# A change to a kernel

A Trainium2 kernel in raw Bass. Each change is traced through the code before it is run; then its result is given, and at the end why.

## The inputs

From the reference program:

~~~python
D_MODEL = 1024
BATCH = 1
SEQ = 512
DEPTH = 1
CHUNK = 64
GMLP_BLOCK = 128
GMLP_GROUPS = 8
GMLP_WIDTH = D_MODEL
GMLP_GROUP_WIDTH = GMLP_WIDTH // GMLP_GROUPS
HEAD_DIM = 64
N_HEADS = D_MODEL // HEAD_DIM
N_KV_HEADS = 4
WINDOW = 128
WINDOW_CHUNKS = WINDOW // CHUNK
ATTN_WIDTH = N_HEADS * HEAD_DIM
KV_WIDTH = N_KV_HEADS * HEAD_DIM
IN_SPLITS = (GMLP_WIDTH, GMLP_WIDTH, ATTN_WIDTH, KV_WIDTH, KV_WIDTH, D_MODEL, D_MODEL)
IN_WIDTH = sum(IN_SPLITS)
N_GROUPS = 4
EXPERTS_PER_GROUP = 8
N_EXPERTS = N_GROUPS * EXPERTS_PER_GROUP
TOP_K = 2
D_EXPERT = D_MODEL // 2
EPS = 1e-6
NEG_INF = -1e30
kernel_name = "hybrid_gmlp_swa_hmoe_block"
_drawn_inputs = setup_inputs
def setup_inputs(seed: int = 0) -> dict:
    key = jax.random.key(seed)
    ks = jax.random.split(key, 24)
    f32 = jnp.float32
    L = DEPTH
    def nrm(k, shape, scale):
        return jax.random.normal(k, shape, f32) * scale
    return {
        "x": nrm(ks[0], (BATCH, SEQ, D_MODEL), 1.0),
        "norm_mix_g": 1.0 + nrm(ks[1], (L, D_MODEL), 0.02),
        "w_in": nrm(ks[2], (L, D_MODEL, IN_WIDTH), D_MODEL ** -0.5),
        "gate_bias": nrm(ks[3], (L, 2 * D_MODEL), 0.1),
        "gmlp_ln_g": 1.0 + nrm(ks[4], (L, GMLP_WIDTH), 0.02),
        "gmlp_ln_b": nrm(ks[5], (L, GMLP_WIDTH), 0.02),
        "gmlp_w_s": nrm(ks[6], (L, GMLP_GROUPS, GMLP_BLOCK, GMLP_BLOCK), 0.5 * GMLP_BLOCK ** -0.5),
        "gmlp_b_s": 1.0 + nrm(ks[7], (L, GMLP_GROUPS, GMLP_BLOCK), 0.1),
        "attn_sinks": nrm(ks[8], (L, N_HEADS), 0.5),
        "w_branch_a": nrm(ks[9], (L, GMLP_WIDTH, D_MODEL), GMLP_WIDTH ** -0.5),
        "w_branch_b": nrm(ks[10], (L, ATTN_WIDTH, D_MODEL), ATTN_WIDTH ** -0.5),
        "w_out": nrm(ks[11], (L, D_MODEL, D_MODEL), D_MODEL ** -0.5),
        "norm_ffn_g": 1.0 + nrm(ks[12], (L, D_MODEL), 0.02),
        "w_router_group": nrm(ks[13], (L, D_MODEL, N_GROUPS), D_MODEL ** -0.5),
        "b_router_group": nrm(ks[14], (L, N_GROUPS), 0.01),
        "w_router_expert": nrm(ks[15], (L, D_MODEL, N_EXPERTS), D_MODEL ** -0.5),
        "b_router_expert": nrm(ks[16], (L, N_EXPERTS), 0.01),
        "w_gate": nrm(ks[17], (L, N_EXPERTS, D_MODEL, D_EXPERT), D_MODEL ** -0.5),
        "w_up": nrm(ks[18], (L, N_EXPERTS, D_MODEL, D_EXPERT), D_MODEL ** -0.5),
        "w_down": nrm(ks[19], (L, N_EXPERTS, D_EXPERT, D_MODEL), D_EXPERT ** -0.5),
        "norm_final_g": 1.0 + nrm(ks[20], (D_MODEL,), 0.02),
    }
def setup_inputs(seed=0):
    import zlib
    import numpy as np
    out = dict(_drawn_inputs(seed))
    spreads = {}
    factors = {'gmlp_ln_g': 3.913,
     'gmlp_ln_b': 4.912,
     'attn_sinks': 3.509,
     'b_router_group': 4.166,
     'b_router_expert': 3.314,
     'norm_final_g': 2.95}
    for name, (base, spread) in spreads.items():
        noise = np.random.default_rng([zlib.crc32(name.encode()), seed]).standard_normal(out[name].shape)
        drawn = base * np.exp(spread * noise) if base else spread * noise
        out[name] = __import__('jax').numpy.asarray(drawn.astype(out[name].dtype))
    for name, factor in factors.items():
        out[name] = (out[name] * factor).astype(out[name].dtype)
    return out
~~~

## The kernel

This version passes the check below. Parts that the changes do not touch are left out, as marked.

~~~python
from contextlib import ExitStack
import numpy as np
import concourse.bass as bass
from concourse import mybir
F32 = mybir.dt.float32
F32R = mybir.dt.float32r
BF16 = mybir.dt.bfloat16
I32 = mybir.dt.int32
ALU = mybir.AluOpType
ACT = mybir.ActivationFunctionType
AX = mybir.AxisListType
# ... lines 12 to 17 stand in the diff
                b_router_group, w_router_expert, b_router_expert, w_gate, w_up, w_down,
                norm_final_g, out):
    _, SEQ, D = x.shape
    TT = SEQ // P
    KT = D // P
    GROUPS = gmlp_w_s.shape[1]
    H = attn_sinks.shape[1]
    KVW = (w_in.shape[2] - 5 * D) // 2
    HD = D // H
    KVH = KVW // HD
    REP = H // KVH
    BAND = P + HD
    NG = w_router_group.shape[2]
    NE = w_router_expert.shape[2]
    EPG = NE // NG
    DE = w_gate.shape[3]
    FT = DE // P
    ROWS = 64
# ... lines 36 to 38 left out
    MAX_OV = SEQ // ROWS - 1
    NR = NG + NE
# ... lines 41 to 43 left out
    base = -(-nc.sbuf_base // 64) * 64
    def at(name, shape, dt, kb):
        return nc.alloc_sbuf_tensor_at(name, shape, dt, offset=base + int(kb * KB))
# ... lines 47 to 67 left out
    mgT_hi = at("mgT_hi", [P, KT, SEQ], F32R, 96)
    mgT_lo = at("mgT_lo", [P, KT, SEQ], F32R, 112)
# ... lines 70 to 79 left out
    gbuf = [at(f"gbuf{b}", [P, SEQ], F32, 214 + 2 * b) for b in range(2)]
    vec_rows = at("vec_rows", [3 * KT, P], F32, 214)
    ident = at("ident", [P, P], F32, 218)
    small = at("small", [P, 204], F32, 218.5)
    ones_row = at("ones_row", [1, P], F32, 219.3125)
    W = [at(f"W{u}", [P, 8 * DE], F32, 16 * u) for u in range(6)]
# ... lines 86 to 101 stand in the diff
    onehot = at("onehot", [P, TT, P], BF16, 206)
    weight_a = at("weight_a", [P, TT, P], F32, 128)
    weight_b = at("weight_b", [P, TT, P], F32, 130)
# ... lines 105 to 111 stand in the diff
        taken[0] += n
        assert taken[0] <= 204
        return small[:, taken[0] - n:taken[0]]
    mix_g, gate_b, sinks = col(KT), col(2 * KT), col(H)
    mean_sq, rstd, root_work = col(TT), col(TT), col(TT)
    ln_stats, ln_mv = col(TT * 12), col(TT * 2)
# ... lines 118 to 139 stand in the diff
    ov_expert = at("ov_expert", [1, OV_TILES], I32, 199.625)
    ov_count = at("ov_count", [1, 1], I32, 199.6875)
    ctx = ExitStack()
    with ctx:
        bank = [ctx.enter_context(nc.psum_tensor(f"bank{i}", [P, 512], F32)) for i in range(8)]
        def sem(name):
            return ctx.enter_context(nc.semaphore(name))
# ... lines 147 to 189 left out
        ZV, Q, KVA, ZU, GA, GB, WO = 0, 4, 8, 10, 14, 22, 30
        UNITS = len(units)
# ... lines 192 to 194 left out
        x_loaded, x_reloaded = sem("x_loaded"), sem("x_reloaded")
        consts_loaded, late_loaded = sem("consts_loaded"), sem("late_loaded")
        unit_loaded = [sem("unit_loaded0"), sem("unit_loaded1")]
        hi_split, lo_split = sem("hi_split"), sem("lo_split")
        half_used = sem("half_used")
        ident_made, iota_made, route_iotas_made = sem("ident_made"), sem("iota_made"), sem("route_iotas_made")
# ... lines 201 to 204 left out
        dve_tile_done, gate_used = sem("dve_tile_done"), sem("gate_used")
        wsT_psum, wsT_ready, ln_ready = sem("wsT_psum"), sem("wsT_ready"), sem("ln_ready")
        va_psum, va_ready = sem("va_psum"), sem("va_ready")
        sv_done, sp_ready = sem("sv_done"), sem("sp_ready")
        alibi_ready, scores_done, scores_read, negmax_ready = (
            sem(n) for n in ("alibi_ready", "scores_done", "scores_read", "negmax_ready"))
        exp_done, probs_ready, turned, probsT_ready = (
            sem(n) for n in ("exp_done", "probs_ready", "turned", "probsT_ready"))
# ... lines 213 to 220 stand in the diff
            sem(n) for n in ("logitsT_done", "logitsT_ready", "logits_turned"))
        route_sub, route_exp, picked_ready, ranks_done, routed = (
            sem(n) for n in ("route_sub", "route_exp", "picked_ready", "ranks_done", "routed"))
        w_loaded = [sem(f"w_loaded{u}") for u in range(6)]
        row_step, onehot_ready = sem("row_step"), sem("onehot_ready")
        pack_done, pack_a, pack_b = sem("pack_done"), sem("pack_a"), sem("pack_b")
        gate_done, up_done, silu_ready, rows_ready, rows_turned, actT_ready = (
            sem(n) for n in ("gate_done", "up_done", "silu_ready", "rows_ready", "rows_turned", "actT_ready"))
        y_left, y_right, y_hi_ready, y_lo_ready = (sem(n) for n in ("y_left", "y_right", "y_hi_ready", "y_lo_ready"))
        weights_turned, row_weight_ready, onehotT_ready = (
# ... lines 231 to 236 stand in the diff
                if c % 2 == 0:
                    eng.wait_ge(half_used, c // 2 + 1)
# ... lines 239 to 242 left out
            elif c < WO:
# ... lines 244 to 251 left out
        SPREAD_BANKS = ((0, 1, 2, 3), (4, 7, 0, 1))
# ... lines 253 to 257 left out
        def _(sp):
# ... lines 259 to 306 left out
            for t in range(TT):
                sp.wait_ge(result_ready, t + 1)
                sp.dma_start(out[0, t * P:(t + 1) * P, :], result[:, t, :]).then_inc(out_stored, 16)
            sp.wait_ge(out_stored, 16 * TT)
        @block.gpsimd
        def _(pool):
            pool.memset(ident[:, :], 0.0).then_inc(ident_made, 1)
            pool.wait_ge(ident_made, 1)
            pool.affine_select(out=ident[:, :], in_=ident[:, :], compare_op=ALU.not_equal, fill=1.0, base=0,
# ... lines 316 to 322 stand in the diff
                      allow_small_or_imprecise_dtypes=True).then_inc(route_iotas_made, 1)
            pool.iota(first_row[:, :], pattern=[[ROWS, NE]], base=0, channel_multiplier=0,
# ... lines 325 to 334 stand in the diff
            pe.wait_ge(consts_loaded, 16 * 7)
            pe.transpose(bank[7][:, 0:3 * KT], vec_rows[:, :], ident[0:3 * KT, 0:3 * KT]).then_inc(vecs_psum, 1)
            pe.wait_ge(normed, TT)
            for k in range(KT):
                if k >= 4:
                    pe.wait_ge(xg_ready, k - 3)
                for t in range(TT):
                    mm = pe.transpose(bank[k % 4][:, t * P:(t + 1) * P], xn_tok[:, t, k * P:(k + 1) * P], ident[:, :])
                mm.then_inc(xnT_psum, 1)
            def three(dst, hi_w, lo_w, hi_x, lo_x, start, stop):
# ... lines 345 to 355 stand in the diff
                        pe.wait_ge(act_tile_read, 2 * c - 3 + t)
                    if c >= WO and kh == 0 and c >= WO + 2:
                        pe.wait_ge(h_ready, 2 * (c - WO) - 3 + t)
                    for k in range(WIDE):
                        kk = kh * WIDE + k
                        ts = slice(t * P, (t + 1) * P)
                        dst = bank[t][:, :]
                        first, last = (kh == 0 and k == 0), (kh == 1 and k == WIDE - 1)
                        pe.matmul(dst, xT_hi[:, kk, ts], w_h[:, k, :], start=first, stop=False)
                        pe.matmul(dst, xT_hi[:, kk, ts], w_l[:, k, :], start=False, stop=False)
                        mm = pe.matmul(dst, xT_lo[:, kk, ts], w_h[:, k, :], start=False, stop=last)
                    if kh == 1:
                        mm.then_inc(done, 1)
                if kh == 0:
                    mm.then_inc(half_used, 1)
            def tall_tile(c, m, dst, xT_hi, xT_lo, done):
# ... lines 372 to 376 left out
                for k in range(KT):
                    mm = three(dst, w_h[:, k, ms], w_l[:, k, ms], xT_hi[:, k, :], xT_lo[:, k, :],
# ... lines 379 to 436 left out
            for c in range(ZU, GA):
                for m in range(2):
# ... lines 439 to 451 left out
                    for b in range(TT):
                        mm = pe.matmul(bank[2][:, b * P:(b + 1) * P], v_tok[:, b, g * P:(g + 1) * P], wsT[:, g, :],
# ... lines 454 to 468 left out
            for u in range(4):
                for m in range(2):
                    act_tile(GB + 2 * u, m, 36 + 2 * u + m)
                for m in range(2):
                    if u == 0 and m == 0:
                        pe.wait_ge(att_ready, STEPS // 2)
                    d = 8 + 2 * u + m
                    pe.wait_ge(gate_used, 8 + d - 1)
# ... lines 477 to 512 stand in the diff
                for c in range(KT):
                    for t in range(TT):
                        for j in range(3):
                            mm = pe.matmul(bank[2 + c // 4][:, (c % 4) * P:(c % 4 + 1) * P],
                                           hn_part[j][:, t, c, :], onehot[:, t, :],
                                           start=(t == 0 and j == 0), stop=(t == TT - 1 and j == 2))
                    if c % 4 == 3:
                        mm.then_inc(pack_done, 1)
            def project(i, u, dst, done):
                for s in range(2):
                    pe.wait_ge(w_loaded[u + s], 16 * i + 16)
                for c in range(KT):
# ... lines 525 to 528 left out
                    for s in range(2):
                        mm = pe.matmul(dst[s * ROWS:(s + 1) * ROWS, :], packT[:, c, s * ROWS:(s + 1) * ROWS],
                                       W[u + s][:, c * DE:(c + 1) * DE], start=(c == 0), stop=(c == KT - 1))
                mm.then_inc(done, 1)
            def expert_pair(i):
                project(i, 0, bank[0], gate_done)
                project(i, 2, bank[1], up_done)
                for t in range(TT):
                    mm = pe.transpose(bank[7][:, t * P:(t + 1) * P], weight_a[:, t, :], ident[:, :])
                mm.then_inc(weights_turned, 1)
                pe.wait_ge(rows_ready, i + 1)
                for c in range(FT):
                    mm = pe.transpose(bank[4][:, c * P:(c + 1) * P], act_rows[:, c, :], ident[:, :])
                mm.then_inc(rows_turned, 1)
                pe.wait_ge(actT_ready, i + 1)
                for n, done in enumerate((y_left, y_right)):
                    pe.wait_ge(w_loaded[4 + n], 32 * i + 32)
                    for c in range(FT):
                        for s in range(2):
                            mm = pe.matmul(bank[5 + n][s * ROWS:(s + 1) * ROWS, :], actT[:, c, s * ROWS:(s + 1) * ROWS],
# ... lines 549 to 552 left out
                for n in range(2):
                    pe.wait_ge(y_lo_ready, 2 * i + n + 1)
                    for t in range(TT):
                        if n == 1 and t >= 2:
                            pe.wait_ge(h_added, 8 * i + t - 1)
                        dst = bank[SPREAD_BANKS[n][t]][:, :]
                        pe.matmul(dst, onehotT[:, t * P:(t + 1) * P], y_hi[:, n * 512:(n + 1) * 512], start=True, stop=False)
                        pe.matmul(dst, onehotT[:, t * P:(t + 1) * P], y_lo[:, n * 512:(n + 1) * 512],
                                  start=False, stop=True).then_inc(spread_done, 1)
                pe.wait_ge(h_added, 8 * i + TT)
# ... lines 563 to 569 stand in the diff
            with pe.If(n_over > 0):
# ... lines 571 to 573 left out
        def _(act):
            consts = [(vec_rows[0:KT, :], norm_mix_g[0].rearrange("(k p) -> k p", p=P)),
                      (vec_rows[KT:3 * KT, :], gate_bias[0].rearrange("(k p) -> k p", p=P)),
                      (sinks, attn_sinks[0].partition_broadcast(P)),
# ... lines 578 to 584 left out
            for t in range(TT):
                act.activation(xn_tok[:, t, :], x_tok[:, t, :], ACT.Square, scale=float(D) ** -0.5,
                               accum_out=mean_sq[:, t:t + 1]).then_inc(square_summed, 1)
# ... lines 588 to 595 left out
            def start_unit(c):
                if c + 1 < UNITS:
                    split_hi(c + 1)
# ... lines 599 to 633 left out
            for c in range(Q, ZU):
                start_unit(c)
                for m in range(2):
# ... lines 637 to 640 left out
                    dst = qT[:, j, :] if j < 8 else kT[:, j - 8, :] if j < 10 else vaT[:, j - 10, :]
# ... lines 642 to 658 left out
            for u in range(4):
                start_unit(GB + 2 * u)
                for m in range(2):
                    j = 2 * u + m
                    gate_tile(36 + j, ACT.Tanh, bias=gate_b[:, KT + j:KT + j + 1], scale=0.5)
                start_unit(GB + 2 * u + 1)
            act.wait_ge(merged_ready, KT)
            act.dma_start(h_tok[:, :, :], x[0].rearrange("(t p) d -> p t d", p=P)).then_inc(x_reloaded, 16)
# ... lines 667 to 703 stand in the diff
                act.activation(actT[:, :, :], bank[4][:, :].rearrange("p (c q) -> p c q", c=FT),
                               ACT.Copy).then_inc(actT_ready, 1)
                act.wait_ge(row_weight_ready, i + 1)
                for n, done in enumerate((y_left, y_right)):
# ... lines 708 to 716 stand in the diff
            n_over = act.value_load(ov_count[0:1, 0:1], min_val=0, max_val=OV_TILES)
            with act.If(n_over > 0):
                with act.Fori(PAIRS, PAIRS + OV_PAIRS) as i:
# ... lines 720 to 727 stand in the diff
            steps = [0]
            def then(instruction):
                instruction.then_inc(dve_step, 1)
                steps[0] += 1
                dve.wait_ge(dve_step, steps[0])
            def inverse_root(y, value):
                then(dve.tensor_scalar(value, value, EPS, None, ALU.add))
                then(dve.tensor_scalar(y.bitcast(I32), value.bitcast(I32), -0.5, float(0x5F3759DF), ALU.mult, ALU.add))
                for _ in range(4):
                    work = root_work[:, 0:y.shape[1]]
# ... lines 738 to 763 left out
            def start_unit(c):
                if c + 1 < UNITS:
                    split_lo(c + 1)
            def make_alibi():
# ... lines 768 to 774 left out
                for h in range(H):
                    last = dve.scalar_tensor_tensor(out=alibi[:, h, :], in0=dist[:, :], scalar=-slopes[h],
# ... lines 777 to 794 left out
            def attention_slot(s):
# ... lines 796 to 805 left out
                if s < STEPS:
# ... lines 807 to 814 left out
                    for r in range(0, REP, 2):
                        last = dve.scalar_tensor_tensor(
# ... lines 817 to 885 left out
            for u in range(4):
                start_unit(GB + 2 * u)
                start_unit(GB + 2 * u + 1)
                for m in range(2):
# ... lines 890 to 892 left out
                    dve.wait_ge(merged_ready, j)
                    dve.scalar_tensor_tensor(out=merged[:, :], in0=gbuf[j % 2][:, :], scalar=1.0, in1=bank[2 + j % 2][:, :],
                                             op0=ALU.add, op1=ALU.mult).then_inc(gate_used, 1)
                    dve.wait_ge(gate_used, 16 + j + 1)
                    then(dve.tensor_tensor(merged[:, :], merged[:, :], branch_a[:, j, :], ALU.add))
                    then(dve.tensor_scalar(mgT_hi[:, j, :], merged[:, :], 0.5, None, ALU.mult))
# ... lines 899 to 964 stand in the diff
                                          op0=ALU.mult, op1=ALU.add))
            then(dve.tensor_reduce(v2, em[:, :, :], AX.X, ALU.max))
            dve.tensor_tensor(gap, v2, v1, ALU.subtract).then_inc(route_sub, 1)
# ... lines 968 to 998 stand in the diff
            def make_onehot(i):
                for t in range(TT):
                    for weights, row, w in ((weight_a, row_first, w_first), (weight_b, row_second, w_second)):
                        dve.tensor_scalar(weights[:, t, :], row_iota[:, :], row[:, t:t + 1], w[:, t:t + 1],
                                          ALU.is_equal, ALU.mult).then_inc(row_step, 1)
                dve.wait_ge(row_step, 10 * i + 8)
                dve.tensor_tensor(weight_a[:, :, :], weight_a[:, :, :], weight_b[:, :, :], ALU.add).then_inc(row_step, 1)
                dve.wait_ge(row_step, 10 * i + 9)
                dve.tensor_scalar(onehot[:, :, :], weight_a[:, :, :], 0.0, None, ALU.is_gt).then_inc(onehot_ready, 1)
                dve.tensor_scalar(row_first, row_first, -float(P), None, ALU.add)
                dve.tensor_scalar(row_second, row_second, -float(P), None, ALU.add).then_inc(row_step, 1)
                dve.wait_ge(row_step, 10 * i + 10)
            def copy_pack(i):
# ... lines 1012 to 1025 stand in the diff
                                  silu_g[:, :].rearrange("q (p c) -> q p c", c=FT),
                                  bank[1][:, :].rearrange("q (p c) -> q p c", c=FT), ALU.mult).then_inc(rows_ready, 1)
                dve.wait_ge(weights_turned, i + 1)
                dve.tensor_reduce(row_weight, bank[7][:, :], AX.X, ALU.add).then_inc(row_weight_ready, 1)
                dve.tensor_scalar(onehotT[:, :], bank[7][:, :], 0.0, None, ALU.is_gt).then_inc(onehotT_ready, 1)
                make_onehot(i + 1)
                dve.wait_ge(row_weight_ready, i + 1)
                for n in range(2):
                    dve.wait_ge(y_hi_ready, 2 * i + n + 1)
                    dve.scalar_tensor_tensor(out=y_lo[:, n * 512:(n + 1) * 512], in0=bank[5 + n][:, :], scalar=row_weight,
                                             in1=y_hi[:, n * 512:(n + 1) * 512].bitcast(F32), op0=ALU.mult,
                                             op1=ALU.subtract).then_inc(y_lo_ready, 1)
                for n in range(2):
                    for t in range(TT):
                        dve.wait_ge(spread_done, 8 * i + TT * n + t + 1)
# ... lines 1041 to 1047 stand in the diff
            with dve.If(n_over > 0):
                with dve.Fori(PAIRS, PAIRS + OV_PAIRS) as i:
                    expert_pair(i)
            dve.memset(root_work, 0.0).then_inc(h_final, 1)
            for t in range(2, TT):
                for n in range(2):
                    last = dve.bn_stats(ln_stats[:, t * 12 + n * 6:t * 12 + (n + 1) * 6], h_tok[:, t, n * 512:(n + 1) * 512])
# ... lines 1055 to 1085 left out
~~~

## The check

Each version is built for the chip and then run in the instruction-level simulator with its race detector on. The run must end, and the outputs must be finite and agree with the reference within bounds. A version can fail by a data race, a semaphore race, a deadlock, NaN or inf, wrong values, a read of memory that it has not written, or a refusal by the build. The simulator fills memory that was never written with NaN and refuses most reads of bytes that still belong to an earlier tile.

## Change 1, to the kernel above

~~~diff
--- before.py
+++ after.py
@@ -12,6 +12,7 @@
 P = 128
 EPS = 1e-6
 MASKED = -1e30
+FAR = 8192.0
 KB = 1024
 def build_block(nc, x, norm_mix_g, w_in, gate_bias, gmlp_ln_g, gmlp_ln_b, gmlp_w_s, gmlp_b_s,
                 attn_sinks, w_branch_a, w_branch_b, w_out, norm_ffn_g, w_router_group,
@@ -86,16 +87,16 @@
     hn_part = [at(f"hn_part{j}", [P, TT, KT, P], BF16, 96 + 8 * j) for j in range(3)]
     packT = at("packT", [P, KT, P], F32, 120)
     y_hi = at("y_hi", [P, D], F32R, 124)
-    hn = at("hn", [P, TT, KT, P], F32, 128)
-    hnT = at("hnT", [P, KT, SEQ], F32, 144)
+    hg = at("hg", [P, TT, KT, P], F32, 128)
+    hgT = [at(f"hgT{j}", [P, KT, 2 * P], F32, 144 + 8 * j) for j in range(2)]
     hn_rest = at("hn_rest", [P, TT, KT, P], F32, 160)
     h_tok = at("h_tok", [P, TT, D], F32, 176)
     ffn_g = at("ffn_g", [P, D], F32, 192)
-    w_router = at("w_router", [P, KT, NR], F32, 196)
-    b_router = at("b_router", [NR, 1], F32, 197.5)
-    logitsT = at("logitsT", [NR, SEQ], F32, 214)
-    squares = at("squares", [P, D], F32, 214)
+    w_router = at("w_router", [P, KT, P // 2], F32, 196)
+    logitsT = at("logitsT", [P, SEQ], F32, 214)
+    squares = at("squares", [P, 512], F32, 216)
     logits = at("logits", [P, TT, NR], F32, 198)
+    b_router = at("b_router", [P, NR], F32, 198.5625)
     silu_g = at("silu_g", [P, DE], F32, 200)
     act_rows = at("act_rows", [P, FT, P], F32, 202)
     actT = at("actT", [P, FT, P], F32, 204)
@@ -105,7 +106,7 @@
     y_lo = at("y_lo", [P, D], F32R, 132)
     onehotT = at("onehotT", [P, SEQ], F32R, 136)
     row_iota = at("row_iota", [P, P], F32, 207.5)
-    final_g = at("final_g", [P, D], F32, 144)
+    final_g = at("final_g", [P, D], F32, 138)
     result = at("result", [P, TT, D], F32, 32)
     taken = [0]
     def col(n):
@@ -118,22 +119,25 @@
     neg_max, sink_e, denom = ([col(REP) for _ in range(2)] for _ in range(3))
     w_first, w_second, row_first, row_second = col(TT), col(TT), col(TT), col(TT)
     row_weight = col(1)
+    half_sq = ln_stats[:, 0:2 * TT]
     room = [208.0]
     def temp(name, shape, dt=F32):
         n = int(np.prod(shape[1:])) * 4 / KB
         room[0] += n
         assert room[0] <= 214
         return at(name, shape, dt, room[0] - n)
-    em, sel_a, sel_b, cand, rank = (temp(f"route{i}", [P, TT, NE]) for i in range(5))
+    em, sel_a, sel_b, cand, rank, beyond = (temp(f"route{i}", [P, TT, NE]) for i in range(6))
     picked = temp("picked", [P, TT, NE], BF16)
     expert_iota = temp("expert_iota", [P, NE])
     first_row = temp("first_row", [P, NE])
-    counts, tiles_ov, scan_a, scan_b, delta = (temp(f"route_e{i}", [P, NE]) for i in range(5))
+    tiles_ov, scan_a, scan_b, delta = (temp(f"route_e{i}", [P, NE]) for i in range(4))
     route_t = temp("route_t", [P, 8 * TT])
     r4 = [route_t[:, i * TT:(i + 1) * TT] for i in range(8)]
-    gsel, gcand = temp("gsel", [P, TT, NG]), temp("gcand", [P, TT, NG])
+    gsel, gcand, gexp = (temp(n, [P, TT, NG]) for n in ("gsel", "gcand", "gexp"))
     earlier = at("earlier", [P, P], BF16, 199)
     all_ones = at("all_ones", [P, P], BF16, 199.25)
+    tile_ends = at("tile_ends", [P, NE, MAX_OV], F32, 202)
+    over_end = at("over_end", [P, NE, MAX_OV], F32, 204)
     ov_iota = at("ov_iota", [1, OV_TILES], F32, 199.5)
     ov_cmp = at("ov_cmp", [1, OV_TILES, NE], F32, 202)
     ov_id = at("ov_id", [1, OV_TILES], F32, 199.5625)
@@ -213,8 +217,8 @@
         pv_done, att_ready, merged_ready, h_ready = (
             sem(n) for n in ("pv_done", "att_ready", "merged_ready", "h_ready"))
         dve_step = sem("dve_step")
-        hsq_summed, hn_ready, hnT_psum, hnT_a, hnT_b = (
-            sem(n) for n in ("hsq_summed", "hn_ready", "hnT_psum", "hnT_a", "hnT_b"))
+        hsq_summed, hg_ready, hgT_psum, hgT_a, hgT_b, rstd_ready = (
+            sem(n) for n in ("hsq_summed", "hg_ready", "hgT_psum", "hgT_a", "hgT_b", "rstd_ready"))
         part0_ready, rest_ready, part1_ready, part2_ready = (
             sem(n) for n in ("part0_ready", "rest_ready", "part1_ready", "part2_ready"))
         logitsT_done, logitsT_ready, logits_turned = (
@@ -231,6 +235,7 @@
             sem(n) for n in ("weights_turned", "row_weight_ready", "onehotT_ready"))
         spread_done, h_added = sem("spread_done"), sem("h_added")
         ysq_summed, result_ready, out_stored = sem("ysq_summed"), sem("result_ready"), sem("out_stored")
+        router_cleared, ranks_read, counts_read = sem("router_cleared"), sem("ranks_read"), sem("counts_read")
         h_final = sem("h_final")
         def wait_unit_used(eng, c):
             if c < Q:
@@ -316,7 +321,8 @@
                                pattern=[[-1, P]], channel_multiplier=1).then_inc(ident_made, 1)
             pool.iota(dist_i[:, :], pattern=[[-1, BAND]], base=HD, channel_multiplier=1).then_inc(iota_made, 1)
             pool.wait_ge(att_ready, STEPS // 2)
-            pool.wait_ge(h_ready, 1)
+            pool.wait_ge(merged_ready, KT)
+            pool.memset(w_router[:, :, :], 0.0).then_inc(router_cleared, 1)
             pool.iota(row_iota[:, :], pattern=[[1, P]], base=0, channel_multiplier=0,
                       allow_small_or_imprecise_dtypes=True).then_inc(route_iotas_made, 1)
             pool.iota(expert_iota[:, :], pattern=[[1, NE]], base=0, channel_multiplier=0,
@@ -325,10 +331,22 @@
                       allow_small_or_imprecise_dtypes=True).then_inc(route_iotas_made, 1)
             pool.iota(ov_iota[:, :], pattern=[[1, OV_TILES]], base=0, channel_multiplier=0,
                       allow_small_or_imprecise_dtypes=True).then_inc(route_iotas_made, 1)
+            pool.iota(tile_ends[:, :, :], pattern=[[0, NE], [ROWS, MAX_OV]], base=ROWS, channel_multiplier=0,
+                      allow_small_or_imprecise_dtypes=True).then_inc(route_iotas_made, 1)
             pool.memset(all_ones[:, :], 1.0).then_inc(route_iotas_made, 1)
-            pool.wait_ge(route_iotas_made, 5)
+            pool.wait_ge(route_iotas_made, 6)
             pool.affine_select(out=earlier[:, :], in_=all_ones[:, :], compare_op=ALU.is_gt, fill=0.0, base=0,
                                pattern=[[1, P]], channel_multiplier=-1).then_inc(route_iotas_made, 1)
+            pool.wait_ge(rstd_ready, 1)
+            for t in range(TT):
+                pool.wait_ge(part0_ready, t + 1)
+                pool.scalar_tensor_tensor(out=hn_rest[:, t, :, :], in0=hg[:, t, :, :], scalar=rstd[:, t:t + 1],
+                                          in1=hn_part[0][:, t, :, :], op0=ALU.mult, op1=ALU.subtract).then_inc(rest_ready, 1)
+            pool.wait_ge(rest_ready, TT)
+            for t in range(TT):
+                pool.wait_ge(part1_ready, t + 1)
+                pool.tensor_tensor(hn_part[2][:, t, :, :], hn_rest[:, t, :, :], hn_part[1][:, t, :, :],
+                                   ALU.subtract).then_inc(part2_ready, 1)
         @block.tensor
         def _(pe):
             pe.wait_ge(ident_made, 2)
@@ -345,11 +363,13 @@
                 pe.matmul(dst, hi_w, hi_x, start=start, stop=False)
                 pe.matmul(dst, hi_w, lo_x, start=False, stop=False)
                 return pe.matmul(dst, lo_w, hi_x, start=False, stop=stop)
-            def wide_unit(c, kh, xT_hi, xT_lo, done):
+            def wide_unit(c, kh, xT_hi, xT_lo, done, before_last=None):
                 pe.wait_ge(lo_split, c + 1)
                 w_h = whi[c % 2][:, :].rearrange("p (k n) -> p k n", k=WIDE)
                 w_l = wlo[c % 2][:, :].rearrange("p (k n) -> p k n", k=WIDE)
                 for t in range(TT):
+                    if before_last and t == TT - 1:
+                        before_last()
                     if c == 0 and t == 0:
                         pe.wait_ge(xnT_ready, KT)
                     if c < Q and kh == 0 and c >= 2:
@@ -477,36 +497,47 @@
                     tall_tile(GB + 2 * u + 1, m, bank[2 + d % 2][:, :], attT_hi, attT_lo, dve_tile_done)
             pe.wait_ge(act_tile_read, 44)
             pe.wait_ge(merged_ready, KT)
-            for c in range(WO, UNITS):
-                wide_unit(c, c % 2, mgT_hi, mgT_lo, dve_tile_done)
-            for t in range(TT):
-                pe.wait_ge(hn_ready, t + 1)
+            def turn_h(t):
+                pe.wait_ge(hg_ready, TT + t + 1)
                 if t >= 2:
-                    pe.wait_ge(hnT_a, t - 1)
-                    pe.wait_ge(hnT_b, t - 1)
+                    pe.wait_ge(hgT_a, t - 1)
+                    pe.wait_ge(hgT_b, t - 1)
                 for c in range(KT):
                     mm = pe.transpose(bank[4 + 2 * (t % 2) + c // 4][:, (c % 4) * P:(c % 4 + 1) * P],
-                                      hn[:, t, c, :], ident[:, :])
-                mm.then_inc(hnT_psum, 1)
-            pe.wait_ge(hnT_a, TT)
-            pe.wait_ge(hnT_b, TT)
+                                      hg[:, t, c, :], ident[:, :])
+                mm.then_inc(hgT_psum, 1)
+            def route(j):
+                pe.wait_ge(hgT_a, 2 * j + 2)
+                pe.wait_ge(hgT_b, 2 * j + 2)
+                pe.wait_ge(h_ready, TT + 1 + j)
+                if j == 0:
+                    pe.wait_ge(late_loaded, 16 * 5)
+                for c in range(KT):
+                    mm = pe.matmul(bank[j][(c % 2) * 64:(c % 2 + 1) * 64, 0:2 * P], w_router[:, c, :], hgT[j][:, c, :],
+                                   start=(c < 2), stop=(c >= KT - 2))
+                mm.then_inc(logitsT_done, 1)
+            def turn_first_tiles():
+                for t in range(2):
+                    turn_h(t)
+            for c in range(WO, UNITS):
+                wide_unit(c, c % 2, mgT_hi, mgT_lo, dve_tile_done, turn_first_tiles if c == UNITS - 1 else None)
+            route(0)
+            turn_h(2)
+            turn_h(3)
+            route(1)
             pe.wait_ge(h_ready, 8)
-            pe.wait_ge(late_loaded, 16 * 5)
-            for c in range(KT):
-                mm = pe.matmul(bank[0][0:NR, :], w_router[:, c, :], hnT[:, c, :], start=(c == 0), stop=(c == KT - 1))
-            mm.then_inc(logitsT_done, 1)
-            pe.wait_ge(logitsT_ready, 1)
-            for t in range(TT):
-                mm = pe.transpose(bank[1][:, t * NR:(t + 1) * NR], logitsT[:, t * P:(t + 1) * P], ident[0:NR, 0:NR])
+            for t in range(TT):
+                pe.wait_ge(logitsT_ready, t // 2 + 1)
+                mm = pe.transpose(bank[2][:, t * P:(t + 1) * P], logitsT[:, t * P:(t + 1) * P], ident[:, :])
             mm.then_inc(logits_turned, 1)
             pe.wait_ge(picked_ready, 1)
-            pe.wait_ge(route_iotas_made, 6)
+            pe.wait_ge(route_iotas_made, 7)
             for t in range(TT):
                 for tp in range(t + 1):
-                    mm = pe.matmul(bank[2][:, t * NE:(t + 1) * NE], earlier[:, :] if tp == t else all_ones[:, :],
+                    mm = pe.matmul(bank[3][:, t * NE:(t + 1) * NE], earlier[:, :] if tp == t else all_ones[:, :],
                                    picked[:, tp, :], start=(tp == 0), stop=(tp == t))
             for t in range(TT):
-                mm = pe.matmul(bank[3][:, 0:NE], all_ones[:, :], picked[:, t, :], start=(t == 0), stop=(t == TT - 1))
+                mm = pe.matmul(bank[0][:, 0:NE], all_ones[:, :], picked[:, t, :], start=(t == 0), stop=(t == TT - 1))
             mm.then_inc(ranks_done, 1)
             def gather_rows(i):
                 pe.wait_ge(onehot_ready, i + 1)
@@ -563,7 +594,9 @@
                 gather_rows(i + 1)
                 pe.wait_ge(h_added, 8 * i + 8)
             pe.wait_ge(part2_ready, TT)
+            pe.wait_ge(ranks_read, 1)
             gather_rows(0)
+            pe.wait_ge(counts_read, 1)
             with pe.Fori(0, PAIRS) as i:
                 expert_pair(i)
             n_over = pe.value_load(ov_count[0:1, 0:1], min_val=0, max_val=OV_TILES)
@@ -667,37 +700,50 @@
             late = [(ffn_g[:, :], norm_ffn_g[0].partition_broadcast(P)),
                     (w_router[:, :, 0:NG], w_router_group[0].rearrange("(p c) n -> p c n", p=P)),
                     (w_router[:, :, NG:NR], w_router_expert[0].rearrange("(p c) n -> p c n", p=P)),
-                    (b_router[0:NG, :], b_router_group[0].rearrange("(p a) -> p a", a=1)),
-                    (b_router[NG:NR, :], b_router_expert[0].rearrange("(p a) -> p a", a=1))]
+                    (b_router[:, 0:NG], b_router_group[0].partition_broadcast(P)),
+                    (b_router[:, NG:NR], b_router_expert[0].partition_broadcast(P))]
+            act.wait_ge(router_cleared, 1)
             for dst, src in late:
                 act.dma_start(dst, src).then_inc(late_loaded, 16)
             for c in range(WO, UNITS):
                 start_unit(c)
-            for t in range(TT):
-                act.wait_ge(h_ready, TT + t + 1)
-                act.wait_ge(hsq_summed, t)
-                act.activation(squares[:, :], h_tok[:, t, :], ACT.Square, scale=float(D) ** -0.5,
-                               accum_out=mean_sq[:, t:t + 1]).then_inc(hsq_summed, 1)
-            for t in range(TT):
-                act.wait_ge(hnT_psum, t + 1)
-                act.activation(hnT[:, 0:4, t * P:(t + 1) * P],
-                               bank[4 + 2 * (t % 2)][:, :].rearrange("p (c q) -> p c q", c=4),
-                               ACT.Copy).then_inc(hnT_a, 1)
-            for t in range(TT):
-                act.wait_ge(hn_ready, t + 1)
-                act.activation(hn_part[0][:, t, :, :], hn[:, t, :, :], ACT.Copy).then_inc(part0_ready, 1)
-            for t in range(TT):
+            def square_h(n, t):
+                act.wait_ge(h_ready, TT * n + t + 1)
+                if n or t:
+                    act.wait_ge(hsq_summed, TT * n + t)
+                act.activation(squares[:, :], h_tok[:, t, n * 512:(n + 1) * 512], ACT.Square, scale=float(D) ** -0.5,
+                               accum_out=half_sq[:, TT * n + t:TT * n + t + 1]).then_inc(hsq_summed, 1)
+            def copy_hgT(t):
+                act.wait_ge(hgT_psum, t + 1)
+                act.activation(hgT[t // 2][:, 0:4, (t % 2) * P:(t % 2 + 1) * P],
+                               bank[4 + 2 * (t % 2)][:, :].rearrange("p (c q) -> p c q", c=4), ACT.Copy).then_inc(hgT_a, 1)
+            for t in range(TT):
+                square_h(0, t)
+            for t in range(TT - 1):
+                square_h(1, t)
+            copy_hgT(0)
+            copy_hgT(1)
+            square_h(1, TT - 1)
+            copy_hgT(2)
+            copy_hgT(3)
+            act.wait_ge(rstd_ready, 1)
+            for t in range(TT):
+                act.activation(hn_part[0][:, t, :, :], hg[:, t, :, :], ACT.Copy,
+                               scale=rstd[:, t:t + 1]).then_inc(part0_ready, 1)
+            for t in range(TT):
+                if t == 2:
+                    act.wait_ge(route_sub, 1)
+                    act.activation(gexp[:, :, :], gexp[:, :, :], ACT.Exp).then_inc(route_exp, 1)
+                    act.wait_ge(route_sub, 2)
+                    act.activation(r4[5], r4[5], ACT.Exp).then_inc(route_exp, 1)
                 act.wait_ge(rest_ready, t + 1)
                 act.activation(hn_part[1][:, t, :, :], hn_rest[:, t, :, :], ACT.Copy).then_inc(part1_ready, 1)
-            act.wait_ge(route_sub, 1)
-            act.activation(gsel[:, :, :], gsel[:, :, :], ACT.Exp).then_inc(route_exp, 1)
-            act.wait_ge(route_sub, 2)
-            act.activation(r4[5], r4[5], ACT.Exp).then_inc(route_exp, 1)
             def copy_pack(i):
                 act.wait_ge(pack_done, 2 * i + 1)
                 act.activation(packT[:, 0:4, :], bank[2][:, :].rearrange("p (c q) -> p c q", c=4),
                                ACT.Copy).then_inc(pack_a, 1)
             def expert_pair(i):
+                copy_pack(i)
                 act.wait_ge(gate_done, i + 1)
                 act.activation(silu_g[:, :], bank[0][:, :], ACT.Silu).then_inc(silu_ready, 1)
                 act.wait_ge(rows_turned, i + 1)
@@ -708,9 +754,7 @@
                     act.wait_ge(done, i + 1)
                     act.activation(y_hi[:, n * 512:(n + 1) * 512], bank[5 + n][:, :], ACT.Copy,
                                    scale=row_weight).then_inc(y_hi_ready, 1)
-                copy_pack(i + 1)
             act.wait_ge(h_ready, 8)
-            copy_pack(0)
             act.dma_start(final_g[:, :], norm_final_g.partition_broadcast(P)).then_inc(late_loaded, 16)
             with act.Fori(0, PAIRS) as i:
                 expert_pair(i)
@@ -720,8 +764,9 @@
                     expert_pair(i)
             act.wait_ge(h_final, 1)
             for t in range(2):
-                act.wait_ge(ysq_summed, t)
-                act.activation(squares[:, :], h_tok[:, t, :], ACT.Square, scale=float(D) ** -0.5,
+                if t:
+                    act.wait_ge(ysq_summed, t)
+                act.activation(result[:, t, :], h_tok[:, t, :], ACT.Square, scale=float(D) ** -0.5,
                                accum_out=mean_sq[:, t:t + 1]).then_inc(ysq_summed, 1)
         @block.vector
         def _(dve):
@@ -899,66 +944,73 @@
                     dve.scalar_tensor_tensor(out=mgT_lo[:, j, :], in0=merged[:, :], scalar=0.5,
                                              in1=mgT_hi[:, j, :].bitcast(F32), op0=ALU.mult,
                                              op1=ALU.subtract).then_inc(merged_ready, 1)
-            for c in range(WO, UNITS):
-                start_unit(c)
-                for t in range(TT if c % 2 else 0):
-                    n = (c - WO) // 2
-                    dve.wait_ge(x_reloaded, 16)
-                    dve.wait_ge(dve_tile_done, 16 + 4 * n + t + 1)
-                    part = h_tok[:, t, n * 512:(n + 1) * 512]
-                    dve.tensor_tensor(part, bank[t][:, :], part, ALU.add).then_inc(h_ready, 1)
+            def add_h(n, t):
+                dve.wait_ge(dve_tile_done, 16 + 4 * n + t + 1)
+                part = h_tok[:, t, n * 512:(n + 1) * 512]
+                dve.tensor_tensor(part, bank[t][:, :], part, ALU.add).then_inc(h_ready, 1)
+            def gain_h(n, t):
+                half = slice(n * 512, (n + 1) * 512)
+                dve.wait_ge(h_ready, TT * n + t + 1)
+                dve.tensor_tensor(hg[:, t, :, n * 64:(n + 1) * 64].rearrange("q c p -> q p c"),
+                                  h_tok[:, t, half].rearrange("q (p c) -> q p c", c=KT),
+                                  ffn_g[:, half].rearrange("q (p c) -> q p c", c=KT), ALU.mult).then_inc(hg_ready, 1)
+            def copy_hgT(t):
+                dve.wait_ge(hgT_psum, t + 1)
+                dve.tensor_copy(hgT[t // 2][:, 4:8, (t % 2) * P:(t % 2 + 1) * P],
+                                bank[5 + 2 * (t % 2)][:, :].rearrange("p (c q) -> p c q", c=4)).then_inc(hgT_b, 1)
+            def copy_logitsT(j):
+                dve.wait_ge(logitsT_done, j + 1)
+                dve.tensor_copy(logitsT[:, j * 2 * P:(j + 1) * 2 * P], bank[j][:, 0:2 * P]).then_inc(logitsT_ready, 1)
+            start_unit(WO)
+            start_unit(WO + 1)
+            dve.wait_ge(x_reloaded, 16)
+            for t in range(TT):
+                add_h(0, t)
+            start_unit(WO + 2)
+            dve.wait_ge(lo_split, UNITS)
             dve.wait_ge(late_loaded, 16 * 5)
-            dve.wait_ge(h_ready, 8)
-            dve.wait_ge(hsq_summed, TT)
+            for t in range(TT):
+                gain_h(0, t)
+            for t in range(TT):
+                if t == TT - 1:
+                    copy_hgT(0)
+                    copy_hgT(1)
+                add_h(1, t)
+                gain_h(1, t)
+            dve.wait_ge(hsq_summed, 2 * TT)
+            then(dve.tensor_tensor(mean_sq, half_sq[:, 0:TT], half_sq[:, TT:2 * TT], ALU.add))
             inverse_root(rstd, mean_sq)
-            for t in range(TT):
-                dve.scalar_tensor_tensor(out=hn[:, t, :, :].rearrange("q c p -> q p c"),
-                                         in0=h_tok[:, t, :].rearrange("q (p c) -> q p c", c=KT),
-                                         scalar=rstd[:, t:t + 1], in1=ffn_g[:, :].rearrange("q (p c) -> q p c", c=KT),
-                                         op0=ALU.mult, op1=ALU.mult).then_inc(hn_ready, 1)
-            for t in range(TT):
-                dve.wait_ge(hnT_psum, t + 1)
-                dve.tensor_copy(hnT[:, 4:8, t * P:(t + 1) * P],
-                                bank[5 + 2 * (t % 2)][:, :].rearrange("p (c q) -> p c q", c=4)).then_inc(hnT_b, 1)
-            dve.wait_ge(hn_ready, TT)
-            for t in range(TT):
-                dve.wait_ge(part0_ready, t + 1)
-                dve.tensor_tensor(hn_rest[:, t, :, :], hn[:, t, :, :], hn_part[0][:, t, :, :],
-                                  ALU.subtract).then_inc(rest_ready, 1)
-            dve.wait_ge(rest_ready, TT)
-            for t in range(TT):
-                dve.wait_ge(part1_ready, t + 1)
-                dve.tensor_tensor(hn_part[2][:, t, :, :], hn_rest[:, t, :, :], hn_part[1][:, t, :, :],
-                                  ALU.subtract).then_inc(part2_ready, 1)
-            dve.wait_ge(logitsT_done, 1)
-            dve.tensor_scalar(logitsT[:, :], bank[0][0:NR, :], b_router[:, 0:1], None, ALU.add).then_inc(logitsT_ready, 1)
-            dve.wait_ge(logits_turned, 1)
-            then(dve.tensor_copy(logits[:, :, :], bank[1][:, 0:TT * NR].rearrange("p (t n) -> p t n", t=TT)))
-            dve.wait_ge(route_iotas_made, 6)
-            glog, elog = logits[:, :, 0:NG], logits[:, :, NG:NR]
-            gmax, best, p_group, v1, v2, gap = r4[:6]
+            dve.memset(root_work, 0.0).then_inc(rstd_ready, 1)
+            copy_logitsT(0)
+            copy_hgT(2)
+            copy_hgT(3)
+            copy_logitsT(1)
             def wide_t(a, n):
                 return a.unsqueeze(2).to_broadcast([P, TT, n])
             def wide_e(a, n=NE):
                 return a[:, 0:n].unsqueeze(1).to_broadcast([P, TT, n])
+            dve.wait_ge(logits_turned, 1)
+            two_parts = bank[2][:, :].rearrange("p (t s n) -> p t s n", t=TT, s=2)
+            then(dve.tensor_copy(logits[:, :, :], two_parts[:, :, 0, 0:NR]))
+            then(dve.tensor_tensor(logits[:, :, :], logits[:, :, :], two_parts[:, :, 1, 0:NR], ALU.add))
+            then(dve.tensor_tensor(logits[:, :, :], logits[:, :, :], wide_t(rstd, NR), ALU.mult))
+            then(dve.tensor_tensor(logits[:, :, :], logits[:, :, :], wide_e(b_router, NR), ALU.add))
+            dve.wait_ge(route_iotas_made, 7)
+            glog, elog = logits[:, :, 0:NG], logits[:, :, NG:NR]
+            gmax, best, p_group, v1, v2, gap = r4[:6]
             def first_of(values, top, chosen, work, n):
                 then(dve.tensor_tensor(work, values, wide_t(top, n), ALU.is_equal))
-                then(dve.tensor_scalar(work, work, -64.0, None, ALU.mult))
-                then(dve.tensor_tensor(work, work, wide_e(expert_iota, n), ALU.add))
+                then(dve.scalar_tensor_tensor(out=work, in0=work, scalar=-64.0, in1=wide_e(expert_iota, n),
+                                              op0=ALU.mult, op1=ALU.add))
                 then(dve.tensor_reduce(best, work, AX.X, ALU.min))
                 then(dve.tensor_tensor(chosen, work, wide_t(best, n), ALU.is_equal))
             then(dve.tensor_reduce(gmax, glog, AX.X, ALU.max))
-            dve.tensor_tensor(gsel[:, :, :], glog, wide_t(gmax, NG), ALU.subtract).then_inc(route_sub, 1)
-            dve.wait_ge(route_exp, 1)
-            then(dve.tensor_reduce(p_group, gsel[:, :, :], AX.X, ALU.add))
-            then(dve.reciprocal(p_group, p_group))
+            dve.tensor_tensor(gexp[:, :, :], glog, wide_t(gmax, NG), ALU.subtract).then_inc(route_sub, 1)
             first_of(glog, gmax, gsel[:, :, :], gcand[:, :, :], NG)
             then(dve.tensor_scalar(gcand[:, :, :], gsel[:, :, :], -1.0, -MASKED, ALU.add, ALU.mult))
-            for t in range(TT):
-                by_group = lambda a: a[:, t, :].rearrange("p (g e) -> p g e", g=NG)
-                over = lambda a: a[:, t, :].unsqueeze(2).to_broadcast([P, NG, EPG])
-                then(dve.tensor_tensor(by_group(em), elog[:, t, :].rearrange("p (g e) -> p g e", g=NG), over(gsel), ALU.mult))
-                then(dve.tensor_tensor(by_group(em), by_group(em), over(gcand), ALU.add))
+            then(dve.tensor_tensor(em[:, :, :].rearrange("p t (g e) -> p t g e", g=NG),
+                                   elog.rearrange("p t (g e) -> p t g e", g=NG),
+                                   gcand[:, :, :].unsqueeze(3).to_broadcast([P, TT, NG, EPG]), ALU.add))
             then(dve.tensor_reduce(v1, em[:, :, :], AX.X, ALU.max))
             first_of(em[:, :, :], v1, sel_a[:, :, :], cand[:, :, :], NE)
             then(dve.scalar_tensor_tensor(out=em[:, :, :], in0=sel_a[:, :, :], scalar=2 * MASKED, in1=em[:, :, :],
@@ -968,31 +1020,18 @@
             first_of(em[:, :, :], v2, sel_b[:, :, :], cand[:, :, :], NE)
             dve.tensor_tensor(picked[:, :, :], sel_a[:, :, :], sel_b[:, :, :], ALU.add).then_inc(picked_ready, 1)
             dve.wait_ge(route_exp, 2)
-            then(dve.tensor_scalar(v1, gap, 1.0, None, ALU.add))
-            then(dve.reciprocal(v1, v1))
-            then(dve.tensor_tensor(w_first, v1, p_group, ALU.mult))
-            then(dve.tensor_tensor(w_second, gap, w_first, ALU.mult))
+            dve.tensor_scalar(v1, gap, 1.0, None, ALU.add)
+            then(dve.tensor_reduce(p_group, gexp[:, :, :], AX.X, ALU.add))
+            then(dve.tensor_tensor(v1, v1, p_group, ALU.mult))
+            then(dve.reciprocal(w_first, v1))
+            dve.tensor_tensor(w_second, gap, w_first, ALU.mult)
             dve.wait_ge(ranks_done, 1)
-            dve.tensor_copy(rank[:, :, :], bank[2][:, 0:TT * NE].rearrange("p (t e) -> p t e", t=TT))
-            then(dve.tensor_copy(counts[:, :], bank[3][:, 0:NE]))
-            then(dve.tensor_scalar(tiles_ov[:, :], counts[:, :], float(ROWS), None, ALU.is_gt))
-            for j in range(2, MAX_OV + 1):
-                then(dve.scalar_tensor_tensor(out=tiles_ov[:, :], in0=counts[:, :], scalar=float(ROWS * j),
-                                              in1=tiles_ov[:, :], op0=ALU.is_gt, op1=ALU.add))
-            then(dve.tensor_copy(scan_a[:, :], tiles_ov[:, :]))
-            src, dst, shift = scan_a, scan_b, 1
-            while shift < NE:
-                dve.tensor_copy(dst[:, 0:shift], src[:, 0:shift])
-                then(dve.tensor_tensor(dst[:, shift:], src[:, shift:], src[:, 0:NE - shift], ALU.add))
-                src, dst, shift = dst, src, 2 * shift
-            sums = src
-            then(dve.tensor_tensor(delta[:, :], sums[:, :], tiles_ov[:, :], ALU.subtract))
-            then(dve.tensor_scalar(delta[:, :], delta[:, :], float(ROWS), float(ROWS * (NE - 1)), ALU.mult, ALU.add))
-            then(dve.tensor_tensor(delta[:, :], delta[:, :], first_row[:, :], ALU.subtract))
-            then(dve.tensor_scalar(cand[:, :, :], rank[:, :, :], float(ROWS), None, ALU.is_ge))
-            then(dve.tensor_tensor(cand[:, :, :], cand[:, :, :], wide_e(delta), ALU.mult))
-            then(dve.tensor_tensor(rank[:, :, :], rank[:, :, :], cand[:, :, :], ALU.add))
-            then(dve.tensor_tensor(rank[:, :, :], rank[:, :, :], wide_e(first_row), ALU.add))
+            ranks = bank[3][:, 0:TT * NE].rearrange("p (t e) -> p t e", t=TT)
+            dve.tensor_scalar(beyond[:, :, :], ranks, float(ROWS), None, ALU.is_ge)
+            then(dve.tensor_tensor(rank[:, :, :], ranks, wide_e(first_row), ALU.add))
+            dve.scalar_tensor_tensor(out=rank[:, :, :], in0=beyond[:, :, :], scalar=FAR, in1=rank[:, :, :],
+                                     op0=ALU.mult, op1=ALU.add).then_inc(ranks_read, 1)
+            dve.wait_ge(ranks_read, 1)
             for chosen, rows in ((sel_a, row_first), (sel_b, row_second)):
                 then(dve.tensor_tensor(cand[:, :, :], chosen[:, :, :], rank[:, :, :], ALU.mult))
                 then(dve.tensor_reduce(rows, cand[:, :, :], AX.X, ALU.add))
@@ -1012,14 +1051,33 @@
                 dve.wait_ge(pack_done, 2 * i + 2)
                 dve.tensor_copy(packT[:, 4:8, :], bank[3][:, :].rearrange("p (c q) -> p c q", c=4)).then_inc(pack_b, 1)
             make_onehot(0)
+            then(dve.tensor_tensor(over_end[:, :, :], bank[0][:, 0:NE].unsqueeze(2).to_broadcast([P, NE, MAX_OV]),
+                                   tile_ends[:, :, :], ALU.is_gt))
+            dve.tensor_reduce(tiles_ov[:, :], over_end[:, :, :], AX.X, ALU.add).then_inc(counts_read, 1)
+            dve.wait_ge(counts_read, 1)
+            then(dve.tensor_copy(scan_a[:, :], tiles_ov[:, :]))
+            src, dst, shift = scan_a, scan_b, 1
+            while shift < NE:
+                dve.tensor_copy(dst[:, 0:shift], src[:, 0:shift])
+                then(dve.tensor_tensor(dst[:, shift:], src[:, shift:], src[:, 0:NE - shift], ALU.add))
+                src, dst, shift = dst, src, 2 * shift
+            sums = src
+            then(dve.tensor_tensor(delta[:, :], sums[:, :], tiles_ov[:, :], ALU.subtract))
+            then(dve.tensor_scalar(delta[:, :], delta[:, :], float(ROWS), float(ROWS * (NE - 1)) - FAR, ALU.mult, ALU.add))
+            then(dve.tensor_tensor(delta[:, :], delta[:, :], first_row[:, :], ALU.subtract))
+            then(dve.tensor_tensor(beyond[:, :, :], beyond[:, :, :], wide_e(delta), ALU.mult))
+            for chosen, rows in ((sel_a, row_first), (sel_b, row_second)):
+                then(dve.tensor_tensor(cand[:, :, :], chosen[:, :, :], beyond[:, :, :], ALU.mult))
+                then(dve.tensor_reduce(best, cand[:, :, :], AX.X, ALU.add))
+                then(dve.tensor_tensor(rows, rows, best, ALU.add))
             then(dve.tensor_tensor(ov_cmp[:, :, :], sums[0:1, :].unsqueeze(1).to_broadcast([1, OV_TILES, NE]),
                                    ov_iota[:, :].unsqueeze(2).to_broadcast([1, OV_TILES, NE]), ALU.is_le))
             then(dve.tensor_reduce(ov_id[:, :], ov_cmp[:, :, :], AX.X, ALU.add))
             then(dve.tensor_scalar(ov_id[:, :], ov_id[:, :], float(NE - 1), None, ALU.min))
             then(dve.tensor_copy(ov_expert[:, :], ov_id[:, :]))
             dve.tensor_copy(ov_count[:, :], sums[0:1, NE - 1:NE]).then_inc(routed, 1)
-            copy_pack(0)
             def expert_pair(i):
+                copy_pack(i)
                 dve.wait_ge(silu_ready, i + 1)
                 dve.wait_ge(up_done, i + 1)
                 dve.tensor_tensor(act_rows[:, :, :].rearrange("q c p -> q p c"),
@@ -1041,7 +1099,6 @@
                         part = h_tok[:, t, n * 512:(n + 1) * 512]
                         dve.tensor_tensor(part, bank[SPREAD_BANKS[n][t]][:, :], part, ALU.add).then_inc(h_added, 1)
                 dve.wait_ge(h_added, 8 * i + 8)
-                copy_pack(i + 1)
             with dve.Fori(0, PAIRS) as i:
                 expert_pair(i)
             n_over = dve.value_load(ov_count[0:1, 0:1], min_val=0, max_val=OV_TILES)
~~~

### Trace

1. The hunks in order.
 - `FAR = 8192.0` is added.
 - `hn`, `hnT` become `hg` (128–144 KB) and `hgT[0..1]` (144–152, 152–160). `w_router` is padded to 64 columns, `logitsT` to 128 partitions, `squares` shrinks to 216–218, `b_router` moves to 198.5625.
 - `final_g` moves to 138–142.
 - `half_sq` aliases `ln_stats`; `beyond`, `gexp`, `tile_ends`, `over_end` are added, `counts` goes.
 - Semaphores `hg_ready`, `hgT_*`, `rstd_ready`, `router_cleared`, `ranks_read`, `counts_read`.
 - Pool: wait on `merged_ready`, memset of `w_router`, a sixth iota/memset, and the rest/part2 work.
 - PE: `before_last`, `turn_h`, `route`; ranks in bank 3, counts in bank 0; new waits around `gather_rows(0)`.
 - Act: half-row squares, `copy_hgT`, scaled part0, exps inside the part1 loop, `copy_pack` at the head of `expert_pair`, final squares into `result`.
 - DVE: `add_h`, `gain_h`, late rstd, rewritten routing, overflow work after `make_onehot(0)`, `copy_pack` moved.

2. Space. `w_router`: 8·64·4 = 2048 B, 196–198. `logits`: 4·36·4 = 576 B, to 198.5625; `b_router` 144 B, to about 198.703, below `earlier` at 199. Temps: 6·512 + 512 + 2·128 + 4·128 + 128 + 3·64 = 4672 B against 6144 from 208 to 214. `tile_ends` is 32·7·4 = 896 B at 202, `over_end` the same at 204. They fit.

3. Could the last projection unit deadlock with the transposes? With UNITS = 34, unit 33 runs tiles 0, 1, 2, then `turn_first_tiles`. `turn_h(0)` needs `hg_ready` 5, `turn_h(1)` 6. DVE has made 4 by `gain_h(0, t)`, then `add_h(1, 0)` waits `dve_tile_done` 21, which tile 0 posts; `gain_h(1, 0)` makes 5, the next two 6 and 7. At t = 3 DVE runs `copy_hgT(0)`, `copy_hgT(1)`, needing `hgT_psum` 1 and 2, already coming from PE. PE then does tile 3, count 24, and DVE proceeds. Act squares (1, 0..2) need `h_ready` 5..7, and its two copies come before `square_h(1, 3)`, which needs 8. No cycle.

4. Onward: `route(0)` needs `hgT_a`, `hgT_b` 2 and `h_ready` 5 (bank 0 read). `turn_h(2)` needs `hg_ready` 7 and copies 1; `turn_h(3)` 8 and 2. DVE waits `hsq_summed` 8, all Act squares, none needing later PE work. `route(1)` needs copies 4 and `h_ready` 6. DVE's `copy_logitsT(0)`, `copy_hgT(2)`, `(3)`, `copy_logitsT(1)` follow PE's order.

5. Do the two router groups in one bank spoil each other? Even c writes partitions 0–63, odd c 64–127, with `start=(c < 2)`. The Trainium skill's PSUM page confines clearing to the quadrants written, so c = 0 clears quadrants 0–1 and c = 1 clears 2–3. The last writes are c = 6 and 7. Columns 36–63 of `w_router` are zeroed by Pool before the DMAs, via `act.wait_ge(router_cleared, 1)`. `logitsT` is therefore wholly defined.

6. The turned result is four 128-column blocks in bank 2, each with s = 0 and s = 1 halves of 64. DVE copies s = 0, adds s = 1 with only one PSUM input, multiplies by `rstd`, adds the bias. Scaling after the linear map equals the old logits. `h_ready` 8 frees bank 2 beforehand.

7. Is early writing of `hg` and `hgT` safe over what the weight split uses? `gain_h` comes after `dve.wait_ge(lo_split, UNITS)`; `start_unit(WO + 2)` splits unit 33, so the count is reachable. `hgT[0]` is filled while unit 33 still multiplies, `hgT[1]` only after `dve_tile_done` 24. The addresses of the staging and split buffers are in left-out lines, so nothing printed shows an overlap.

8. Who still reads `hg` when others overwrite it? `weight_a` and `weight_b` cover 128–132, which is `hg` t = 0. DVE reaches `make_onehot(0)` after `route_exp` 2; Act issues those exps at t == 2, after waiting `rest_ready` 2. Pool's read of t = 0 is finished, and Pool had waited `part0_ready` 1, so Act's read is too. `final_g` covers parts of t = 2 and 3; Act starts that DMA after `rest_ready` 4 and `hgT_psum` 4. These two overlaps are ordered.

9. Pool: t runs 0..3 on `part0_ready` 1..4, then `rest_ready` 4, then `part1_ready` 1..4. The GPSIMD page's warning about cross-core reads between consecutive instructions is met by the explicit wait, and partitions are the same anyway. All operands are SBUF. `rstd_ready` is posted after the chained root and after the last gain on DVE. `hn_part` over `mgT_hi` is safe because rstd follows tile 24. Iota count: six, wait 6, select makes 7; both readers wait 7.

10. Act's route: do the exps deadlock with Pool or PE? `route_sub` 1 and 2 need DVE routing, which needs `logits_turned`; the copies by Act on which that rests are finished. PE's `part2_ready` wait comes after `ranks_done`. DVE's wait on `ranks_done` needs `picked_ready`, posted earlier. Closed. `gexp` is separate from `gsel`, so the exp in place no longer meets `first_of`.

11. Values. Experts outside the group get `elog` − 1e30; inside, + 0. p_group is now a sum, and `w_first` = 1/((1+gap)·sum): the same product. Rows at or beyond 64 get +8192, so `make_onehot(0)` never matches them against 0..127. Later `beyond·delta` adds 64·(exclusive sum) + 64·31 − 8192 − 64e, removing FAR; rank 64 of the first overflowing expert lands on 2048, the old row, less the 128 already subtracted. `tile_ends` are 64..448, the seven old thresholds.

12. Banks: bank 3 ranks are read before `ranks_read`, for which PE waits before `gather_rows(0)` writes banks 2 and 3. Bank 0 counts are read before `counts_read`, awaited before `expert_pair`. `ov_cmp` overwrites `tile_ends` after its read on the same engine; `then` separates them.

13. The moved `copy_pack(i)`: Act waits `pack_done` 2i+1, DVE 2i+2. Trip 0 uses `gather_rows(0)`; trip i the gather at the end of i − 1; the first overflow trip uses that of the last pair. The spreads write banks 2 and 3 only after `packT` has been used, and DVE's `make_onehot(i + 1)` follows its own wait on 2i+2. `routed` still precedes the pack on which PE depends, so `ov_count` is ordered.

14. `result` as scratch lies over `W[2]`. `h_final` follows every `up_done`, so PE has finished reading it. DVE's final lines are left out, but a result for t = 0 or 1 needs the accumulated `mean_sq`.

15. The riskiest access is `hg` under early reuse: the `weight_a` case is closed by `act.wait_ge(rest_ready, t + 1)` before the exps, the projection case by `lo_split`, subject to unseen addresses. No printed line leads to a fault; the forecast is a pass.

Verdict before the run: it passes the check (chance of passing: 82 in 100).

### Result

The version was refused by the build.

~~~text
ValueError: I-437: Engine Pool is invalid for TensorScalarPtr instruction. Must be DVE. A scalar_tensor_tensor runs only on the Vector engine (DVE), and the compiler refuses the program. Use nc.vector.scalar_tensor_tensor
  line 1140, in kernel: build_block(nc, *args)
  line 316, in build_block: @block.gpsimd
  line 343, in _: pool.scalar_tensor_tensor(out=hn_rest[:, t, :, :], in0=hg[:, t, :, :], scalar=rstd[:, t:t + 1],
~~~

## Trying a fix

The message says that `scalar_tensor_tensor`, built as a TensorScalarPtr instruction, runs only on the Vector engine; its line 343 is Pool's `pool.scalar_tensor_tensor(out=hn_rest[:, t, :, :], ...)`. The change introduced that line when it moved the remainder `hg * rstd - hn_part[0]` from DVE to Pool and fused in the scaling. No order of events matters, since the build refuses the opcode. The repair has to give Pool the same remainder through instructions that it accepts. A `tensor_scalar` with `rstd` as pointer risks the same refusal, and returning to DVE undoes the move. Two `tensor_tensor` steps, with `rstd` broadcast as `wide_t` does it, keep the work on Pool; a semaphore must separate them. Pool's other printed calls are memset, iota, `affine_select` and `tensor_tensor`, so no second place needs mending.

~~~diff
--- before.py
+++ after.py
@@ -238,4 +238,5 @@
         router_cleared, ranks_read, counts_read = sem("router_cleared"), sem("ranks_read"), sem("counts_read")
         h_final = sem("h_final")
+        rest_scaled = sem("rest_scaled")
         def wait_unit_used(eng, c):
             if c < Q:
@@ -339,8 +340,12 @@
                                pattern=[[1, P]], channel_multiplier=-1).then_inc(route_iotas_made, 1)
             pool.wait_ge(rstd_ready, 1)
+            pool.tensor_tensor(hn_rest[:, :, :, :].rearrange("q t c p -> q t (c p)"),
+                               hg[:, :, :, :].rearrange("q t c p -> q t (c p)"),
+                               rstd.unsqueeze(2).to_broadcast([P, TT, KT * P]), ALU.mult).then_inc(rest_scaled, 1)
+            pool.wait_ge(rest_scaled, 1)
             for t in range(TT):
                 pool.wait_ge(part0_ready, t + 1)
-                pool.scalar_tensor_tensor(out=hn_rest[:, t, :, :], in0=hg[:, t, :, :], scalar=rstd[:, t:t + 1],
-                                          in1=hn_part[0][:, t, :, :], op0=ALU.mult, op1=ALU.subtract).then_inc(rest_ready, 1)
+                pool.tensor_tensor(hn_rest[:, t, :, :], hn_rest[:, t, :, :], hn_part[0][:, t, :, :],
+                                   ALU.subtract).then_inc(rest_ready, 1)
             pool.wait_ge(rest_ready, TT)
             for t in range(TT):
~~~

Pool now issues only `tensor_tensor`, a call already used for `hn_part[2]`. `rest_scaled` orders the product before the subtractions, and `rest_ready` still counts to 4. Every read of `hg` by Pool precedes `rest_ready` 1, so the later reuse by `weight_a` and `final_g` stays ordered. Risks are the broadcast operand on Pool, one more semaphore, and faults that the refusal hid, chiefly overlaps of `hg` or `hgT` with buffers in left-out lines. A pass is likelier than not. Chance of passing: 74 in 100.

The patched version passed the check.

The run confirms that Pool accepts the two `tensor_tensor` steps, the broadcast `rstd` included; the patched version was not run on a chip. That Pool "now issues only `tensor_tensor`" holds for the remainder and `hn_part[2]` alone: its `memset`, `iota` and `affine_select` calls stay. The patch cures the fault and leaves the remainder on Pool. It gives up the fused instruction, and tile 0's subtraction now waits until all four tiles are scaled. That a semaphore "must separate them" stays unproven: no run left it out. Nor did any run test `tensor_scalar` on Pool.

## Why change 1 failed

The rule that decides the case comes from the message: a `scalar_tensor_tensor` runs only on the Vector engine, and the build refuses it on Pool whatever the waits and loop counts are. Before the change, DVE formed the residual with `dve.tensor_tensor` from an `hn` that was already scaled. With `hg` left unscaled, `rstd` had to enter the residual, and the change folded it into the subtraction just as that moved to another engine; the patch shows that a separate multiplication serves as well.

On a chip. The build refuses this version, so no program exists and nothing reaches a chip.

The trace in hindsight. Step 9 went wrong. It walked the Pool loop's counts and closed operand legality with "All operands are SBUF". That tests memory access only; whether Pool may execute `scalar_tensor_tensor` was assumed. The call itself was printed. In the printed lines of the kernel before the change, every `scalar_tensor_tensor` is issued as `dve.`, and Pool's compute calls are `memset`, `affine_select` and `iota`, which marked this as a new pairing of instruction and engine to test.

Step 15 therefore ranked the reuse of `hg` as the riskiest access while an instruction illegal on its engine stood in the diff. Its sentence "No printed line leads to a fault" is false: the printed Pool call is the fault. The patched version leaves that reuse as it was and passes the check.

To carry over. When a change moves arithmetic from one engine to another, check each instruction's own engine legality as well as its operands' memory: a `scalar_tensor_tensor` is refused on Pool, while the `tensor_tensor` subtraction passed the build there.
